# A change to a kernel

A Trainium2 kernel in raw Bass for eight cores. Each change is traced through the code before it is run; then its result is given, and at the end why.

## The inputs

From the reference program:

~~~python
D_MODEL = 2048
BATCH = 8
SEQ = 2048
DEPTH = 1
HEAD_DIM = 128
N_HEADS_SB = 8
N_HEADS_FOX = 8
D_SB = N_HEADS_SB * HEAD_DIM
D_FOX = N_HEADS_FOX * HEAD_DIM
D_FF = -(-8 * D_MODEL // (3 * 256)) * 256
Q_BLOCK = 128
RMS_EPS = 1e-6
SPLIT_SIZES = (D_SB, D_SB, D_SB, D_FOX, D_FOX, D_FOX, N_HEADS_FOX, D_MODEL, D_MODEL)
SPLIT_POINTS = (D_SB, 2 * D_SB, 3 * D_SB,
                3 * D_SB + D_FOX, 3 * D_SB + 2 * D_FOX, 3 * D_SB + 3 * D_FOX,
                3 * D_SB + 3 * D_FOX + N_HEADS_FOX,
                3 * D_SB + 3 * D_FOX + N_HEADS_FOX + D_MODEL)
D_IN = 3 * D_SB + 3 * D_FOX + N_HEADS_FOX + 2 * D_MODEL
kernel_name = "hybrid_stickbreak_forgetting_gated_block"
def setup_inputs(seed: int = 0) -> dict:
    key = jax.random.key(seed)
    ks = jax.random.split(key, 14)
    f32 = jnp.float32
    def dense(k, fan_in, fan_out):
        return jax.random.normal(k, (DEPTH, fan_in, fan_out), f32) * (fan_in ** -0.5)
    def gain(k):
        return 1.0 + 0.02 * jax.random.normal(k, (DEPTH, D_MODEL), f32)
    return {
        "x": jax.random.normal(ks[0], (BATCH, SEQ, D_MODEL), f32),
        "norm_mix_pre": gain(ks[1]),
        "norm_mix_post": gain(ks[2]),
        "w_in": dense(ks[3], D_MODEL, D_IN),
        "b_forget": 3.0 + 0.1 * jax.random.normal(ks[4], (DEPTH, N_HEADS_FOX), f32),
        "w_branch_sb": dense(ks[5], D_SB, D_MODEL),
        "w_branch_fox": dense(ks[6], D_FOX, D_MODEL),
        "w_out": dense(ks[7], D_MODEL, D_MODEL),
        "norm_ffn_pre": gain(ks[8]),
        "norm_ffn_post": gain(ks[9]),
        "w_ffn_gate": dense(ks[10], D_MODEL, D_FF),
        "w_ffn_up": dense(ks[11], D_MODEL, D_FF),
        "w_ffn_down": dense(ks[12], D_FF, D_MODEL),
    }
~~~

## The kernel

This version passes the check below. Parts that the changes do not touch are left out, as marked.

~~~python
import itertools
import numpy as np
import ml_dtypes
from contextlib import ExitStack
import concourse.bass as bass
import concourse.mybir as mybir
from concourse.bass_utils import run_bass_kernel_spmd
F32 = mybir.dt.float32
BF16 = mybir.dt.bfloat16
AF = mybir.ActivationFunctionType
ALU = mybir.AluOpType
D = 2048
S = 2048
NH = 8
DH = 128
DFF = 5632
DIN = 10248
KC = D // 128
FC = DFF // 128
NB = S // 128
NCH = S // 512
EPS = 1e-6
# ... lines 23 to 28 left out
class Res:
    __slots__ = ("name", "w", "rs")
    def __init__(self, name):
        self.name = name
        self.w = None
        self.rs = {}
# ... lines 35 to 39 left out
class Eng:
    def __init__(self, kb, name):
        self.kb = kb
# ... lines 43 to 48 left out
    def wait(self, ev):
        sem, val = ev
        if self.waited.get(sem, 0) >= val:
            return
        self.prog.append(("w", sem, val))
        self.waited[sem] = val
    def tick(self):
        if self.count >= EPOCH:
            self.sem = self.kb.new_sem("e_" + self.name)
            self.own_sems.add(self.sem)
            self.count = 0
        self.count += 1
        return (self.sem, self.count)
    def replay(self, eng):
        for it in self.prog:
            if it[0] == "w":
                eng.wait_ge(it[1], it[2])
            else:
                _, calls, sem, inc = it
# ... lines 68 to 74 left out
class KB:
# ... lines 76 to 84 left out
    def new_sem(self, name):
        self.nsem += 1
        return self.stack.enter_context(self.nc.semaphore(f"{name}_{self.nsem}"))
    def dsem(self, name):
        return DSem(self.new_sem("d_" + name))
    @staticmethod
    def _deps(reads, writes):
        evs = []
        for r in reads:
            if r.w is not None:
                evs.append(r.w)
        for r in writes:
            if r.w is not None:
                evs.append(r.w)
            for s, v in r.rs.items():
                evs.append((s, v))
        return evs
    @staticmethod
    def _commit(ev, reads, writes):
        s, v = ev
        for r in reads:
            if r.rs.get(s, 0) < v:
                r.rs[s] = v
        for r in writes:
            r.w = ev
            r.rs = {}
    def op(self, E, meth, kw, reads=(), writes=()):
        return self.group(E, [(meth, kw)], reads, writes)
    def group(self, E, calls, reads=(), writes=()):
        for ev in self._deps(reads, writes):
            if E is self.pe and ev[0] in E.own_sems:
                continue
            E.wait(ev)
        ev = E.tick()
        E.prog.append(("o", list(calls), ev[0], 1))
        self._commit(ev, reads, writes)
        return ev
    def dma(self, Q, ds, out, in_, reads=(), writes=(), gate=()):
        for r in gate:
            if r.w is not None:
                Q.wait(r.w)
        return self.dma_multi(Q, ds, [(out, in_)], reads, writes)
    def turn(self, Q, ds, out, in_, reads=(), writes=()):
        return self.dma_multi(Q, ds, [(out, in_)], reads, writes, "dma_start_transpose")
    def dma_multi(self, Q, ds, pairs, reads=(), writes=(), meth="dma_start"):
        for ev in self._deps(reads, writes):
            Q.wait(ev)
        Q.prog.append(("o", [(meth, dict(out=o, in_=i)) for o, i in pairs], ds.sem, 16))
        ds.count += 16 * len(pairs)
        ev = (ds.sem, ds.count)
        self._commit(ev, reads, writes)
        return ev
class Alloc:
# ... lines 138 to 147 left out
    def release(self, m):
        keep = []
        for it in self.live:
            (self.dead if it[0] >= m else keep).append(it)
        self.live = keep
        self.top = m
    def kill(self, res):
        keep = []
        for it in self.live:
            (self.dead if it[2] is res else keep).append(it)
        self.live = keep
    def register(self, off, end, res):
        for (o, e, r) in self.dead:
            if o < end and off < e:
                evs = list(r.rs.items())
                if r.w is not None:
                    evs.append(r.w)
                for s_, v in evs:
                    if res.rs.get(s_, 0) < v:
                        res.rs[s_] = v
        self.live.append((off, end, res))
    def alloc(self, name, shape, dtype):
        nbytes = int(np.prod(shape[1:])) * (2 if dtype == BF16 else 4)
        off = (self.top + 63) // 64 * 64
        assert off + nbytes <= self.LIMIT, f"SBUF overflow allocating {name}: {off + nbytes - self.LIMIT} over"
        self.top = off + nbytes
        self.last_off = off
        self.last_end = off + nbytes
        self.n += 1
        return self.nc.alloc_sbuf_tensor_at(f"{name}_{self.n}", shape, dtype, offset=off)
class Filler:
    def __init__(self, items, total):
        self.items = list(items)
        self.n = len(self.items)
        self.total = max(1.0, float(total))
        self.done = 0.0
        self.out = 0
    def tick(self, w=1.0):
        self.done += w
        want = min(self.n, int(self.n * self.done / self.total + 1e-6))
        while self.out < want:
            self.items[self.out]()
            self.out += 1
    def burst(self, k):
        while k > 0 and self.out < self.n:
            self.items[self.out]()
            self.out += 1
            k -= 1
    def flush(self):
        self.burst(self.n)
class Slot:
    def __init__(self, kb, name, shape, dtype, dma=False):
        self.t = kb.al.alloc(name, shape, dtype)
        self.r = Res(name)
        kb.al.register(kb.al.last_off, kb.al.last_end, self.r)
        self.ds = kb.dsem(name) if dma else None
        self.kb = kb
        self.name = name
        self.off = kb.al.last_off
    def view(self, shape, dtype):
        kb = self.kb
        kb.al.n += 1
        return kb.nc.alloc_sbuf_tensor_at(f"{self.name}_v{kb.al.n}", shape, dtype, offset=self.off)
def build_nc(debug=None, upto=99):
    nc = bass.Bass("TRN2", target_bir_lowering=False)
    G = {}
    G["xT"] = nc.dram_tensor("xT", [D, S], F32, kind="ExternalInput").ap()
    G["xq"] = nc.dram_tensor("xq", [NCH, 128, KC, 512], F32, kind="ExternalInput").ap()
    G["wqkv_t"] = nc.dram_tensor("wqkv_t", [48, 128, KC, 128], F32, kind="ExternalInput").ap()
    G["wf_t"] = nc.dram_tensor("wf_t", [128, KC, 8], F32, kind="ExternalInput").ap()
    G["wg_t"] = nc.dram_tensor("wg_t", [32, 128, KC, 128], F32, kind="ExternalInput").ap()
    G["wb_t"] = nc.dram_tensor("wb_t", [KC, 128, 2 * NH, 128], F32, kind="ExternalInput").ap()
    G["wo_t"] = nc.dram_tensor("wo_t", [KC, 128, KC, 128], F32, kind="ExternalInput").ap()
    G["wgu_s"] = nc.dram_tensor("wgu_s", [FC // 2, 2, 128, 4096], F32, kind="ExternalInput").ap()
    G["wfd_t"] = nc.dram_tensor("wfd_t", [KC, 128, FC, 128], F32, kind="ExternalInput").ap()
    G["gains_d"] = nc.dram_tensor("gains", [128, 4 * KC], F32, kind="ExternalInput").ap()
    G["bf_d"] = nc.dram_tensor("bfg", [128, 128], F32, kind="ExternalInput").ap()
    G["cbf_d"] = nc.dram_tensor("cbf", [128, 4 * 128], BF16, kind="ExternalInput").ap()
    G["cf_d"] = nc.dram_tensor("cf32", [128, 2 * 128], F32, kind="ExternalInput").ap()
    G["outT"] = nc.dram_tensor("outT", [D, S], F32, kind="ExternalOutput").ap()
    G["OTs"] = nc.dram_tensor("OTs", [2 * NH, DH, S], BF16).ap()
# ... lines 229 to 234 stand in the diff
    G["dbg"] = None
    if debug is not None:
        G["dbg"] = {k: nc.dram_tensor("dbg_" + k, shp, dt, kind="ExternalOutput").ap()
                    for k, (shp, dt) in debug.items()}
    with ExitStack() as top:
        arena = top.enter_context(nc.sbuf_tensor("arena", [128, 212736], mybir.dt.uint8))
        kb = KB(nc, top)
        kb.al = Alloc(nc)
        banks = []
        pairs = []
        for i in range(4):
            t = top.enter_context(nc.psum_tensor(f"ps{i}", [128, 1024], F32))
            r = (Res(f"ps{2 * i}"), Res(f"ps{2 * i + 1}"))
            pairs.append((t, r))
            banks.append((t[:, 0:512], r[0]))
            banks.append((t[:, 512:1024], r[1]))
        _emit(nc, kb, banks, pairs, G, upto)
        with nc.Block() as block:
            @block.sync
            def _(e):
                kb.sp.replay(e)
            @block.tensor
            def _(e):
                kb.pe.replay(e)
            @block.scalar
            def _(e):
                kb.act.replay(e)
            @block.vector
            def _(e):
                kb.dve.replay(e)
            @block.gpsimd
            def _(e):
                kb.pool.replay(e)
    return nc
def _emit(nc, kb, banks, pairs, G, upto):
    PE, ACT, DVE, POOL, SP = kb.pe, kb.act, kb.dve, kb.pool, kb.sp
    al = kb.al
    xT = G["xT"]
    wqkv_t, wf_t, wg_t, wb_t, wo_t = G["wqkv_t"], G["wf_t"], G["wg_t"], G["wb_t"], G["wo_t"]
    wfd_t = G["wfd_t"]
    gains_d, bf_d, cbf_d, cf_d, outT = G["gains_d"], G["bf_d"], G["cbf_d"], G["cf_d"], G["outT"]
    xq = G["xq"]
    OTs, mixs, hs, ffs, dbg = G["OTs"], G["mixs"], G["hs"], G["ffs"], G["dbg"]
    final_events = []
    cbf = Slot(kb, "cbf", [128, 4 * 128], BF16, dma=True)
# ... lines 280 to 282 left out
    ones_bf = cbf.t[:, 0:128]
    nstrict_bf = cbf.t[:, 128:256]
    nincl_bf = cbf.t[:, 256:384]
    ident_bf = cbf.t[:, 384:512]
    tri_f = cf.t[:, 0:128]
    ones_f = cf.t[:, 128:256]
    TH = 1024
    rstd2 = Slot(kb, "rstd2", [128, TH], F32)
    rstdm = Slot(kb, "rstdm", [128, TH], F32)
    m_u = al.mark()
    uT = Slot(kb, "uT", [128, KC, S], BF16)
    uR = [[Res(f"uT{c}_{j}") for j in range(4)] for c in range(NCH)]
    for r_ in sum(uR, []):
        al.register(uT.off, uT.off + KC * S * 2, r_)
    m_w = al.mark()
    biasT = Slot(kb, "biasT", [128, NCH, NH, NB], F32)
    def finish():
        last = {}
        for sem, val in final_events:
            last[sem] = max(val, last.get(sem, 0))
        for ev in last.items():
            SP.wait(ev)
    def rstd_from_banks(bank_ids, dst_t, dst_r, col0, tmp):
        for i, bi in enumerate(bank_ids):
            bt, br = banks[bi]
            sl = slice(col0 + i * 512, col0 + (i + 1) * 512)
            kb.op(DVE, "tensor_scalar", dict(out=tmp.t[:, 0:512], in0=bt[:, :], scalar1=1.0 / D, scalar2=EPS,
                                             op0=ALU.mult, op1=ALU.add), writes=[br, tmp.r])
            kb.op(ACT, "activation", dict(out=tmp.t[:, 0:512], in_=tmp.t[:, 0:512], func=AF.Ln), writes=[tmp.r])
            kb.op(ACT, "activation", dict(out=dst_t[:, sl], in_=tmp.t[:, 0:512], func=AF.Exp, scale=-0.5),
                  reads=[tmp.r], writes=[dst_r])
# ... lines 314 to 319 left out
    NW = 6
    wbf = [Slot(kb, f"wbf{j}", [128, KC, 128], BF16, dma=True) for j in range(NW)]
    wseq = [(kind, i, j) for i in range(NH) for kind in range(2) for j in (1, 2, 0)]
    ring = banks[2:5]
    pring = banks[0:2]
    bSO = banks[5]
    cnt = {"r": 0, "p": 0, "o": 0, "so": 0, "w": 0}
    def take():
        b_ = ring[cnt["r"] % 3]
        cnt["r"] += 1
        return b_
    def ptake():
        b_ = pring[cnt["p"] % 2]
        cnt["p"] += 1
        return b_
    def load_w(upto_n, after=()):
        while cnt["w"] < min(len(wseq), upto_n):
# ... lines 337 to 339 left out
            dst = wbf[n % NW]
            kb.dma(POOL, dst.ds, dst.t[:, :, :], wqkv_t[kind * 24 + j * 8 + i], writes=[dst.r], gate=after)
    def mk_qkv(par):
        sets = []
        for kind in range(2):
# ... lines 345 to 347 left out
            sets.append((q_, k_, v_))
            for sl in (q_, k_, v_):
                sl.c = [Res(f"{sl.name}c{c}") for c in range(NCH)]
                for r_ in sl.c:
                    al.register(sl.off, sl.off + (NB * 260 if sl is v_ else 2 * S), r_)
            kb.op(POOL, "memset", dict(ap=v_.t[:, :, 128:130], constant=1.0), writes=v_.c)
        return sets
    def rs_of(q):
        sl = (rstdm, rstd2)[q // 2]
        return sl.t[:, (q % 2) * 512:(q % 2) * 512 + 512], sl.r
    def evict(dst_ap, dst_r, bank, tc, kind):
        bt, br_ = bank
        rs, rr = rs_of(tc)
        if kind == 0:
            kb.op(DVE, "scalar_tensor_tensor", dict(out=dst_ap, in0=bt, scalar=SCALE, in1=rs, op0=ALU.mult,
                                                    op1=ALU.mult), reads=[rr], writes=[br_, dst_r])
        elif kind == 1:
            kb.op(DVE, "tensor_tensor", dict(out=dst_ap, in0=bt, in1=rs, op=ALU.mult), reads=[rr], writes=[br_, dst_r])
        else:
            cs = rcol.t[:, 4 * tc:4 * tc + 4].unsqueeze(2).broadcast_to([128, 4, 128])
            kb.op(DVE, "tensor_tensor", dict(out=dst_ap, in0=bt, in1=cs, op=ALU.mult), reads=[rcol.r],
                  writes=[br_, dst_r])
    def proj_tile(n, tc):
        kind, i, j = wseq[n]
        w = wbf[n % NW]
        dst = qkv[i % 2][kind][j]
        st_ = {}
        def half(hf_):
            def f():
                if hf_ == 0:
                    st_["b"] = ptake()
                bt, br_ = st_["b"]
                ks = range(8 * hf_, 8 * hf_ + 8)
                kb.group(PE, [("matmul", dict(out=bt[:, :], lhsT=w.t[:, k, :],
                                              rhs=uT.t[:, k, tc * 512:(tc + 1) * 512],
                                              start=(k == 0), stop=(k == KC - 1))) for k in ks],
                         reads=[w.r] + uR[tc], writes=[br_])
                if hf_ == 1:
                    evict(dst.t[:, tc * 512:(tc + 1) * 512], dst.c[tc], (bt[:, :], br_), tc, j)
            return f
        def vhalf(hf_):
            def f():
                if hf_ == 0:
                    st_["b"] = ptake()
                bt, br_ = st_["b"]
                for a in (2 * hf_, 2 * hf_ + 1):
                    t0 = tc * 512 + a * 128
                    kb.group(PE, [("matmul", dict(out=bt[:, a * 128:(a + 1) * 128], lhsT=uT.t[:, k, t0:t0 + 128],
                                                  rhs=w.t[:, k, :], start=(k == 0), stop=(k == KC - 1)))
                                  for k in range(KC)],
                             reads=[w.r] + uR[tc], writes=[br_])
                if hf_ == 1:
                    evict(dst.t[:, 4 * tc:4 * tc + 4, 0:128], dst.c[tc], (bt.rearrange("p (a b) -> p a b", a=4), br_), tc, j)
# ... lines 401 to 414 left out
    def norm_piece(tc, j):
        bt, br = banks[6 + tc % 2]
# ... lines 417 to 429 left out
        sl = (rstdm, rstd2)[tc // 2]
        rstd_from_banks([6 + tc % 2], sl.t, sl.r, (tc % 2) * 512, tmp1)
    def norm_col(tc):
        rs, rr = rs_of(tc)
        bt, br = banks[4]
# ... lines 435 to 482 left out
    load_w(2, after=[xs[1].r])
    load_w(3, after=[xs[3].r])
    load_w(4, after=[xs[5].r])
    load_w(5, after=[xs[7].r])
# ... lines 487 to 489 left out
        for it in t_:
# ... lines 491 to 506 left out
    for it in seq:
# ... lines 508 to 525 left out
    NKE, NWT = 6, 11
    Wb = [Slot(kb, f"W{i}", [128, 512], BF16) for i in range(4)]
    WT = [Slot(kb, f"WT{i}", [128, 4, 128], BF16, dma=True) for i in range(NWT)]
    be = [Slot(kb, f"be{i}", [128, 512], BF16) for i in range(NKE)]
# ... lines 530 to 538 left out
    for qb in range(NB):
        hi = (qb + 1) * 128
        n = hi
        while hi > 0:
            lo = max(0, hi - 512)
# ... lines 544 to 548 left out
    def sb_A(g, par, qb, n, lo, hi):
        qT, kT, V = qkv[par][0]
        w = hi - lo
        b_, k_, i_, w_, wt = be[g % NKE], ke[g % NKE], In[0], Wb[g % 4], WT[g % NWT]
# ... lines 553 to 558 left out
        kb.group(PE, calls, reads=[qT.c[qb // 4], cbf.r] + kT.c[lo // 512:(hi - 1) // 512 + 1], writes=[zr])
# ... lines 560 to 563 left out
    def sb_S(g, qb, n, lo, hi):
        w = hi - lo
        b_, k_, i_, w_, wt = be[g % NKE], ke[g % NKE], In[0], Wb[g % 4], WT[g % NWT]
# ... lines 567 to 573 left out
    def sb_B(g, hh, par, qb, n, lo, hi):
# ... lines 575 to 578 left out
        nb = (hi - lo) // 128
# ... lines 580 to 593 left out
    def acc(j):
        bt, br_ = banks[6 + j // 2]
# ... lines 596 to 605 left out
        kb.group(PE, calls, reads=[kT.c[b // 4], qT.c[c], cbf.r], writes=[rz])
# ... lines 607 to 620 left out
        kb.group(PE, calls, reads=[V.c[b // 4], p.r], writes=brs)
# ... lines 622 to 647 left out
    def tiles(ns, tcs, then=None):
        out = []
        for n in ns:
            kind, _, j = wseq[n]
# ... lines 652 to 675 left out
    def at(off, name, shape, dtype, dma=False):
        al.top = off
        end = off + int(np.prod(shape[1:])) * (2 if dtype == BF16 else 4)
        for o, e, r in al.live:
            assert not (o < end and off < e), (name, r.name)
        return Slot(kb, name, shape, dtype, dma=dma)
    def gate_tile(w, tc, bi):
        bt, br_ = banks[bi]
        def half(hf_):
            def f():
                kb.group(PE, [("matmul", dict(out=bt[:, :], lhsT=w.t[:, k, :], rhs=uT.t[:, k, tc * 512:(tc + 1) * 512],
                                              start=(k == 0), stop=(k == KC - 1)))
                              for k in range(8 * hf_, 8 * hf_ + 8)], reads=[w.r] + uR[tc], writes=[br_])
            return f
        return [half(0), half(1)]
    def load_A(c):
        for j, src in ((0, wg_t[c]), (1, wg_t[KC + c]), (2, wb_t[c])):
            dst = wg[c % 2][j]
            kb.dma(POOL, dst.ds, dst.t[:, :, :], src, writes=[dst.r])
    wob = G["wob"]
    wob_ds = kb.dsem("wob")
# ... lines 697 to 699 left out
    for i in range(NH):
# ... lines 701 to 704 left out
        fl = Filler(items, 2 * 22)
# ... lines 706 to 752 left out
    for sl in [OT1] + wg[0] + wg[1]:
# ... lines 754 to 758 left out
    NQ = S // 512
    mix_res = [[Res(f"mix{c}_{q}") for q in range(NQ)] for c in range(KC)]
    h_res = [[Res(f"h{c}_{q}") for q in range(NQ)] for c in range(KC)]
    ff_res = [[Res(f"ff{c}_{q}") for q in range(NQ)] for c in range(KC)]
# ... lines 763 to 768 left out
    def at(off_kb, name, shape, dtype, dma=False):
        return at_b(base + int(off_kb * 1024), name, shape, dtype, dma=dma)
    def drop(*slots):
        for s_ in slots:
            al.kill(s_.r)
    stores = {}
    def st2(sl, kind="p"):
        key = sl.name.replace("mh", "fl") if kind == "p" else sl.name
        if (key, kind) not in stores:
            stores[(key, kind)] = kb.dsem("st_" + kind + key)
        return stores[(key, kind)]
    def stat_mm(bi, sq_ap, sq_res, c):
        sb_t, sb_r = banks[bi]
# ... lines 782 to 788 left out
    for rr in mgR:
        for r_ in rr:
            al.register(merged.off, merged.off + KC * TH * 2, r_)
    WO = 156.75
    named = {}
    def sat(off, name, shape, dtype):
        sl = at(off, name, shape, dtype)
        if name not in named:
            named[name] = kb.dsem(name)
        sl.ds = named[name]
# ... lines 799 to 815 left out
    nb = {"a": 0, "w": 0}
    def P5(hf, filler):
        for c in range(KC):
            wgs, wgf, wb = wg[c % 2]
            first = hf == 0 and c == 0
# ... lines 821 to 827 left out
            def gates(tc):
                q = 2 * hf + tc
                tsl = slice(q * 512, (q + 1) * 512)
# ... lines 831 to 834 left out
            def gpost(tc):
                rs, rr = rs_of(2 * hf + tc)
# ... lines 837 to 880 left out
    def load_wo(c):
        dst = wo[nb["w"] % 3]
        nb["w"] += 1
        kb.dma(SP, dst.ds, dst.t[:, :, :], wob[c], reads=[wob_r], writes=[dst.r])
    def WOUT(hf, filler, bset):
        pend = []
# ... lines 887 to 889 left out
        for c in range(KC):
            w = wo[(w0 + c) % 3]
            parts = [range(0, 12), range(12, 16)] if c == 0 else [range(0, 16)]
            bb = [banks[bset[(n + tc) % len(bset)]] for tc in range(2)]
            for ks in parts:
                for tc in range(2):
                    bt, br_ = bb[tc]
# ... lines 897 to 902 left out
            for tc in range(2):
                bt, br_ = bb[tc]
# ... lines 905 to 918 left out
    def hpass_items(hf, sbank0, xh, mh, sqh):
        jobs = [(c, tc) for c in range(KC) for tc in range(2)]
        NJ = len(jobs)
# ... lines 922 to 925 left out
        def load(n):
            if n < NJ:
                c, tc, q, tsl = where(n)
# ... lines 929 to 931 left out
        def make(n):
            c, tc, q, tsl = where(n)
# ... lines 934 to 943 left out
        def stat(n):
            c, tc, q, tsl = where(n)
# ... lines 946 to 948 left out
            def f():
                LA = 2 if len(xh) < 7 else 5
                if n == 0:
                    for x_ in range(LA):
                        load(x_)
                load(n + LA)
                if n < NJ:
                    make(n)
                if 1 <= n <= NJ:
                    square(n - 1)
                if 3 <= n:
                    stat(n - 3)
# ... lines 961 to 965 left out
    FORM_B = {1: 0, 5: 1, 2: 2, 3: 3, 4: 4, 6: 5, 7: 6}
    def u2_items(hf, Ft, FR, hb):
# ... lines 968 to 973 left out
        def mk(k):
            def f():
                if len(hb) > 1:
                    load(k + 1)
                pr = hb[k % len(hb)]
                for i, sl in enumerate(pr):
                    r = k + 8 * i
                    kb.op(DVE, "scalar_tensor_tensor",
                          dict(out=sl.t[:, :], in0=sl.t[:, :], scalar=gains.t[:, 2 * KC + r:2 * KC + r + 1],
                               in1=rstd2.t[:, :], op0=ALU.mult, op1=ALU.mult),
                          reads=[gains.r, rstd2.r], writes=[sl.r])
                B11, B12 = pr[0].t[:, 0:512], pr[0].t[:, 512:1024]
                B21, B22 = pr[1].t[:, 0:512], pr[1].t[:, 512:1024]
                rr = [pr[0].r, pr[1].r]
                for p, a_, b_, op in ((1, B11, B22, ALU.add), (5, B22, None, None), (2, B11, None, None),
                                      (3, B12, B22, ALU.subtract), (4, B21, B11, ALU.subtract),
                                      (6, B11, B12, ALU.add), (7, B21, B22, ALU.add)):
                    dst = Ft.t[:, FORM_B[p], k, :]
                    if b_ is None:
                        kb.op(ACT, "activation", dict(out=dst, in_=a_, func=AF.Copy), reads=rr, writes=[FR[FORM_B[p]]])
                    else:
                        kb.op(DVE, "tensor_tensor", dict(out=dst, in0=a_, in1=b_, op=op), reads=rr,
                              writes=[FR[FORM_B[p]]])
                if len(hb) == 1:
                    load(k + 1)
            return f
# ... lines 1000 to 1003 left out
        for i, r_ in enumerate(FR):
            al.register(Ft.off + 8192 * i, Ft.off + 8192 * (i + 1), r_)
        return Ft, FR
    nofill = Filler([], 1)
    N0 = 12
    FORM_A = {1: (0, 3, ALU.add), 5: (0, 1, ALU.add), 2: (2, 3, ALU.add), 3: (0, None, None), 4: (3, None, None),
# ... lines 1010 to 1018 left out
    def pre_make(j):
        for x, p in enumerate(PORD):
            a_, b_, op = FORM_A[p]
            dst = pf[(7 * j + x) % 6]
# ... lines 1023 to 1032 left out
    fl = Filler([(lambda j: (lambda: pre_make(j // 2) if j % 2 == 1 else None))(j) for j in range(2 * N0)], 2 * N0)
# ... lines 1034 to 1046 left out
    xh = [sat(WO + 2 * i, f"xh{i}", [128, 512], F32) for i in range(4)]
# ... lines 1048 to 1051 left out
    fl = Filler(hp0[:-1], 30)
# ... lines 1053 to 1062 left out
    for r_ in sum(uR, []):
# ... lines 1064 to 1068 left out
    F = [mkF(0, "F0"), None]
# ... lines 1070 to 1072 left out
    dring_ds = [kb.dsem(f"formd{i}") for i in range(8)]
    def mk_dring():
        out = [at(92 + 2 * i, f"formd{i}", [128, 8, 128], BF16) for i in range(8)]
        for sl, ds in zip(out, dring_ds):
# ... lines 1077 to 1086 left out
    for si, seg in enumerate(segs):
# ... lines 1088 to 1109 left out
    def load_stage(s_, now):
        m, i, hs_ = sets[s_]
        sl = stage[slot_of[s_]]
        kb.dma(SP, sl.ds, sl.t[:, :, :].rearrange("p a b -> p (a b)"), wgu_s[i, m], writes=[sl.r])
        ready[s_] = now + (4 if len(hs_) == 2 else 7)
    def produce(now, most):
        while npr[1] < len(prodD):
            s_, p = prodD[npr[1]]
            if not freeD or use_at[(s_, p)] > now + 16 or (s_ > nS[0] and now < dring_from[0]):
                break
            npr[1] += 1
            j = freeD.pop(0)
            dst = dring[j]
            held[(s_, p)] = (dst, j)
            kb.dma(SP, dst.ds, dst.t[:, :, :].rearrange("p a b -> p (a b)"), fd[sets[s_][1], PORD.index(p)],
                   reads=[fd_res[sets[s_][1]][PORD.index(p)]], writes=[dst.r])
        k_ = 0
        while npr[0] < len(prodS):
# ... lines 1128 to 1132 left out
            j = freeS.pop(0)
            sl, dst = stage[slot_of[s_]], formw[j]
            held[(s_, p)] = (dst, j)
            a_, b_, op = FORM_A[p]
            o = dst.t[:, :, :].rearrange("p a b -> p (a b)")
            if b_ is None:
                kb.op(ACT, "activation", dict(out=o, in_=sl.t[:, a_, :], func=AF.Copy), reads=[sl.r], writes=[dst.r])
            else:
                k_ += 1
                kb.op(DVE, "tensor_tensor", dict(out=o, in0=sl.t[:, a_, :], in1=sl.t[:, b_, :], op=op),
                      reads=[sl.r], writes=[dst.r])
            if p == PORD[-1]:
                if s_ == nS[1] - 1:
                    drop(stage[1])
# ... lines 1147 to 1154 left out
    fl = Filler(u2_items(0, F[0][0], F[0][1], hb) + pre_items, KC - 1)
    WOUT(1, fl, [0, 1, 2, 3])
    fl.flush()
    al.kill(merged.r)
    for rr in mgR:
        for r_ in rr:
            al.kill(r_)
    drop(*wo, *hb[0], *hb[1], *mixst, *sqm, tmpB)
    sg = [at(164 + 2 * i, f"sg{i}", [128, 512], F32) for i in range(4)] + [None] * 4
    hb1 = [[at(172 + 4 * j, f"hbx{j}", [128, TH], F32, dma=True) for j in range(2)]]
    snap = [[at(180 + 6 * h + 2 * j, f"sn{h}_{j}", [128, 512], F32) for j in range(3)] for h in range(2)]
    aout = [at(192 + i, f"ao{i}", [128, 512], BF16, dma=True) for i in range(4)]
    xh = [sat(108 + 2 * i, f"xh{i}", [128, 512], F32) for i in range(7)]
# ... lines 1168 to 1171 left out
    def evict_gu(s_, p, h):
        m, i, hs_ = sets[s_]
        par = (s_ % 2) if len(hs_) == 1 else h
        bi = par
        P, R, X = banks[0 + bi], banks[2 + bi], banks[4 + (h if len(hs_) == 2 else 0)]
        sn = snap[par]
        if p in (5, 2, 1):
            src = {5: P, 2: R, 1: X}[p]
            dst = sn[{1: 0, 2: 1, 5: 2}[p]]
            kb.op(ACT, "activation", dict(out=dst.t[:, :], in_=src[0][:, :], func=AF.Copy), writes=[src[1], dst.r])
            if p == 1:
                for j in (1, 2):
                    kb.op(POOL, "tensor_tensor", dict(out=sn[0].t[:, :], in0=sn[0].t[:, :], in1=sn[j].t[:, :],
# ... lines 1185 to 1189 left out
        if m == 0:
            if p in (3, 4):
                kb.op(ACT, "activation", dict(out=g.t[:, :], in_=src[0][:, :], func=AF.Silu), writes=[src[1], g.r])
            else:
                kb.op(DVE, "tensor_tensor", dict(out=g.t[:, :], in0=src[0][:, :], in1=sn[0].t[:, :], op=ALU.add),
# ... lines 1195 to 1199 left out
        if p in (3, 4):
            kb.op(DVE, "tensor_tensor", dict(out=ao.t[:, :], in0=src[0][:, :], in1=g.t[:, :], op=ALU.mult),
                  reads=[g.r], writes=[src[1], ao.r])
        else:
            tp = sn[2 if p == 6 else 1]
            kb.op(DVE, "tensor_tensor", dict(out=tp.t[:, :], in0=src[0][:, :], in1=sn[0].t[:, :], op=ALU.add),
                  reads=[sn[0].r], writes=[src[1], tp.r])
            kb.op(DVE, "tensor_tensor", dict(out=ao.t[:, :], in0=tp.t[:, :], in1=g.t[:, :], op=ALU.mult),
# ... lines 1208 to 1210 left out
        kb.dma(SP, ao.ds, ad[f, :, q * 512:(q + 1) * 512], ao.t[:, :], reads=[ao.r], writes=[a_res[f][q]])
    def gu_step(n):
        s_, p = steps[n]
        m, i, hs_ = sets[s_]
        w, j = held.pop((s_, p))
        for h in hs_:
            par = (s_ % 2) if len(hs_) == 1 else h
            P, R, X = banks[0 + par], banks[2 + par], banks[4 + (h if len(hs_) == 2 else 0)]
            bt, br_ = {5: P, 3: P, 6: P, 2: R, 4: R, 7: R, 1: X}[p]
            Ft, FR = F[h]
            fi = FORM_B[p]
            kb.group(PE, [("matmul", dict(out=bt[:, :], lhsT=w.t[:, k, :], rhs=Ft.t[:, fi, k, :],
                                          start=(p in (5, 2, 1) and k == 0), stop=(k == 7),
                                          skip_group_check=(p in (3, 4, 6, 7)))) for k in range(8)],
                     reads=[w.r, FR[fi]], writes=[br_])
            evict_gu(s_, p, h)
        (freeD if is_d[s_] else freeS).append(j)
        if n == seg_end[0] - 1:
            drop(*dring)
# ... lines 1230 to 1232 left out
    hp1 = hpass_items(1, 6, xh, mh, sqh)
    nA = seg_end[0]
    fl = Filler(hp1, int(nA * 0.55))
    fl2 = None
    for n in range(nA):
        gu_step(n)
        if fl.out < fl.n:
            fl.tick()
        else:
            if fl2 is None:
                drop(*xh, *mh, *sqh, tmpH[0])
                F[1] = mkF(108, "F1")
                fl2 = Filler(u2_items(1, F[1][0], F[1][1], hb1), nA - n - 6)
            fl2.tick()
    fl2.flush()
    drop(*hb1[0])
    for i in range(4):
        sg[4 + i] = at(172 + 2 * i, f"sg{4 + i}", [128, 512], F32)
    for n in range(seg_end[0], seg_end[1]):
        gu_step(n)
    al.kill(F[0][0].r)
    for r_ in F[0][1]:
        al.kill(r_)
    wd = [at(11 * i, f"wd{i}", [128, FC, 128], BF16, dma=True) for i in range(2)]
    NSL = 17
    F1_ORDER = (5, 2, 1, 3, 4, 6, 7)
    a_off = [22 + 8 * i for i in range(4)] + [108 + 8 * FORM_B[p] for p in F1_ORDER] + [56 + 8 * i for i in range(6)]
# ... lines 1260 to 1268 stand in the diff
               reads=[a_res[4 * gi + i][2 * hf + j] for i in range(4) for j in range(2)], writes=[sl.r])
    for n in range(seg_end[1], seg_end[2]):
# ... lines 1271 to 1277 stand in the diff
        if j == 0:
            al.kill(F[1][0].r)
        if s_ == len(sets) - 1:
            al.kill(F[1][1][FORM_B[p]])
            i = 4 + F1_ORDER.index(p)
            mk_as(i)
            load_a(0, i)
    drop(stage[0], *dring, *formw, *sg, *snap[0], *snap[1], *aout)
    for i in range(11, NSL):
        mk_as(i)
    wd.append(at(164, "wd2", [128, FC, 128], BF16, dma=True))
    ffst = [at(175 + 2 * i, f"ffst{i}", [128, 512], F32, dma=True) for i in range(2)]
# ... lines 1290 to 1347 stand in the diff
                                          rhs=sl.t[:, j, tc * 512 + lo:tc * 512 + lo + w],
# ... lines 1349 to 1469 stand in the diff
    s = np.arange(128)[None, :]
    cb = np.concatenate([
        np.ones((128, 128)),
        np.where(s >= j, NEG, 0.0),
        np.where(j > s, NEG, 0.0),
        np.eye(128),
    ], axis=1).astype(ml_dtypes.bfloat16)
    cfm = np.concatenate([(j <= s).astype(np.float32), np.ones((128, 128), np.float32)], axis=1)
    return np.ascontiguousarray(cb), np.ascontiguousarray(cfm)
def make_in_maps(inputs, cores):
    cb, cfm = _consts()
    g = np.stack([np.asarray(inputs[k], np.float32)[0] for k in
                  ("norm_mix_pre", "norm_mix_post", "norm_ffn_pre", "norm_ffn_post")])
    gains = np.ascontiguousarray(g.reshape(4, KC, 128).transpose(2, 0, 1).reshape(128, 4 * KC))
    bfg = np.ascontiguousarray(np.broadcast_to(
        np.tile(np.asarray(inputs["b_forget"], np.float32)[0], NB)[None, :], (128, 128)))
    def tiles(w):
        w = np.asarray(w, np.float32)
        K_, N_ = w.shape
        return np.ascontiguousarray(w.reshape(K_ // 128, 128, N_ // 128, 128).transpose(2, 1, 0, 3))
    def quads(w):
        K_, N_ = w.shape
        t = w.reshape(2, K_ // 256, 128, N_ // 256, 2, 128).transpose(3, 2, 4, 0, 1, 5)
        return np.ascontiguousarray(t).reshape(N_ // 256, 128, -1)
    w_in = np.asarray(inputs["w_in"], np.float32)[0]
    wb = np.concatenate([tiles(np.asarray(inputs["w_branch_sb"], np.float32)[0]),
                         tiles(np.asarray(inputs["w_branch_fox"], np.float32)[0])], axis=2)
    shared = {
# ... lines 1498 to 1504 left out
        "wfd_t": tiles(np.asarray(inputs["w_ffn_down"], np.float32)[0]),
        "gains": gains, "bfg": bfg, "cbf": cb, "cf32": cfm,
# ... lines 1507 to 1509 left out
    for b in cores:
# ... lines 1511 to 1513 left out
        maps.append(m)
    return maps
def kernel(**inputs):
# ... lines 1517 to 1519 left out
    out = np.stack([np.ascontiguousarray(np.asarray(r["outT"], np.float32).T) for r in res.results])
    return out
~~~

## The check

Each version is built for the chip and then run in the instruction-level simulator with its race detector on. The run must end, and the outputs must be finite and agree with the reference within bounds. A version can fail by a data race, a semaphore race, a deadlock, NaN or inf, wrong values, a read of memory that it has not written, or a refusal by the build. The simulator fills memory that was never written with NaN and refuses most reads of bytes that still belong to an earlier tile.

## Change 1, to the kernel above

~~~diff
--- before.py
+++ after.py
@@ -229,6 +229,7 @@
     G["mixs"] = nc.dram_tensor("mixs", [D, S], F32).ap()
     G["hs"] = nc.dram_tensor("hs", [D, S], F32).ap()
     G["wob"] = nc.dram_tensor("wob", [KC, 128, KC, 128], BF16).ap()
+    G["wdb"] = nc.dram_tensor("wdb", [KC, 128, FC, 128], BF16).ap()
     G["fd"] = nc.dram_tensor("fd", [12, 7, 128, 1024], BF16).ap()
     G["ad"] = nc.dram_tensor("ad", [FC, 128, S], BF16).ap()
     G["ffs"] = nc.dram_tensor("ffs", [D, S], F32).ap()
@@ -1260,9 +1261,17 @@
     asl = [at(a_off[i], f"as{i}", [128, 4, TH], BF16, dma=True) for i in range(4)] + [None] * (NSL - 4)
     def mk_as(i):
         asl[i] = at(a_off[i], f"as{i}", [128, 4, TH], BF16, dma=True)
-    def load_wd(n, c):
-        dst = wd[n % 3]
-        kb.dma(POOL, dst.ds, dst.t[:, :, :], wfd_t[c], writes=[dst.r])
+    dseq = [(c, (0, 1)) for c in range(KC)] + [(c, (2,)) for c in range(KC)] + [(c, (3,)) for c in range(KC)]
+    wdb = G["wdb"]
+    wdb_r = [Res(f"wdb{c}") for c in range(KC)]
+    def load_wd(n):
+        if n < KC:
+            kb.dma(POOL, wd[n % 3].ds, wd[n % 3].t[:, :, :], wfd_t[n], writes=[wd[n % 3].r])
+        elif n < len(dseq):
+            kb.dma(ACT, st2(wd[n % 3], "l"), wd[n % 3].t[:, :, :], wdb[dseq[n][0]], reads=[wdb_r[dseq[n][0]]],
+                   writes=[wd[n % 3].r])
+    def keep_wd(n):
+        kb.dma(ACT, st2(wd[n % 3], "s"), wdb[n], wd[n % 3].t[:, :, :], reads=[wd[n % 3].r], writes=[wdb_r[n]])
     def load_a(hf, gi):
         sl = asl[(11 * hf + gi) % NSL]
         kb.dma(SP, sl.ds, sl.t[:, :, :], ad[4 * gi:4 * gi + 4, :, hf * TH:(hf + 1) * TH].rearrange("f p t -> p f t"),
@@ -1271,7 +1280,7 @@
         gu_step(n)
         j = n - seg_end[1]
         if j in (40, 64):
-            load_wd(j // 64, j // 64)
+            load_wd(j // 64)
         if j in (88, 104, 120, 136):
             load_a(0, (j - 88) // 16)
         s_, p = steps[n]
@@ -1290,58 +1299,43 @@
     sqf = [at(179 + i, f"sqf{i}", [128, 512], BF16) for i in range(2)]
     fll = [at(181 + 2 * i, f"fl{i}", [128, 512], F32, dma=True) for i in range(5)]
     hll = [at(104 + 2 * i if i < 2 else 187 + 2 * i, f"hl{i}", [128, 512], F32, dma=True) for i in range(5)]
-    rstd3 = rstdm
-    load_wd(2, 2)
+    tmpD = at(54, "tmpD", [128, 512], F32)
+    load_wd(2)
     for gi in range(0, 6):
         load_a(1, gi)
-    def final_items(jobs, tail):
+    def final_items(jobs):
         NJ = len(jobs)
         LA = len(hll) - 1
-        n0, h0 = nb["f"], nb["h"]
-        nb["h"] += NJ
-        if not tail or jobs[0][1] == 2:
-            nb["f"] += NJ
+        n0 = nb["f"]
+        nb["f"] += NJ
         def load(n):
             if n < NJ:
-                c, q, lo, w = jobs[n]
-                tsl = slice(q * 512 + lo, q * 512 + lo + w)
-                hh_ = hll[(h0 + n) % len(hll)]
-                kb.dma(SP, hh_.ds, hh_.t[:, 0:w], hs[c * 128:(c + 1) * 128, tsl], reads=[h_res[c][q]], writes=[hh_.r])
-                if q < 3:
-                    ff_ = fll[(n0 + n) % len(fll)]
-                    kb.dma(SP, ff_.ds, ff_.t[:, 0:w], ffs[c * 128:(c + 1) * 128, tsl], reads=[ff_res[c][q]],
-                           writes=[ff_.r])
+                c, q = jobs[n]
+                tsl = slice(q * 512, (q + 1) * 512)
+                hh_, ff_ = hll[(n0 + n) % len(hll)], fll[(n0 + n) % len(fll)]
+                kb.dma(SP, hh_.ds, hh_.t[:, :], hs[c * 128:(c + 1) * 128, tsl], reads=[h_res[c][q]], writes=[hh_.r])
+                kb.dma(SP, ff_.ds, ff_.t[:, :], ffs[c * 128:(c + 1) * 128, tsl], reads=[ff_res[c][q]], writes=[ff_.r])
         def start():
             for n in range(LA):
                 load(n)
         def mk(n):
             def f():
-                c, q, lo, w = jobs[n]
-                tsl = slice(q * 512 + lo, q * 512 + lo + w)
-                hh_ = hll[(h0 + n) % len(hll)]
-                if q < 3:
-                    ff_ = fll[(n0 + n) % len(fll)]
-                    ft, fr = ff_.t[:, 0:w], ff_.r
-                else:
-                    ft, fr = ffb.t[:, c, lo:lo + w], ffR[c][lo // 256]
-                col = (q % 2) * 512 + lo
-                kb.op(DVE, "tensor_tensor", dict(out=ft, in0=ft, in1=rstd3.t[:, col:col + w], op=ALU.mult),
-                      reads=[rstd3.r], writes=[fr])
-                kb.op(DVE if tail else POOL, "tensor_tensor", dict(out=ft, in0=ft, in1=hh_.t[:, 0:w], op=ALU.add),
-                      reads=[hh_.r], writes=[fr])
-                if not tail:
-                    ev = kb.dma(POOL, st2(ff_), outT[c * 128:(c + 1) * 128, tsl], ft, reads=[fr])
-                elif q < 3:
-                    ev = kb.dma(ACT, st2(ff_, "a"), outT[c * 128:(c + 1) * 128, tsl], ft, reads=[fr])
-                else:
-                    ev = kb.dma(ACT, st_out, outT[c * 128:(c + 1) * 128, tsl], ft, reads=[fr])
-                final_events.append(ev)
+                c, q = jobs[n]
+                hh_, ff_ = hll[(n0 + n) % len(hll)], fll[(n0 + n) % len(fll)]
+                rs = rstdm.t[:, q * 512:q * 512 + 512] if q < 2 else rstd2.t[:, 0:512]
+                kb.op(DVE, "tensor_tensor", dict(out=ff_.t[:, :], in0=ff_.t[:, :], in1=rs, op=ALU.mult),
+                      reads=[(rstdm if q < 2 else rstd2).r], writes=[ff_.r])
+                kb.op(POOL, "tensor_tensor", dict(out=ff_.t[:, :], in0=ff_.t[:, :], in1=hh_.t[:, :], op=ALU.add),
+                      reads=[hh_.r], writes=[ff_.r])
+                final_events.append(kb.dma(POOL, st2(ff_), outT[c * 128:(c + 1) * 128, q * 512:(q + 1) * 512],
+                                           ff_.t[:, :], reads=[ff_.r]))
                 load(n + LA)
             return f
-        return start, [mk(n) for n in range(NJ)]
-    st_out = kb.dsem("st_out")
-    nb.update(f=0, h=0, d=0, m=0)
-    def down_mm(hf, wdc, bt, br_, tc, gis, lo=0, w=512):
+        return [start] + [mk(n) for n in range(NJ)]
+    nb.update(f=0, d=0, m=0)
+    hold_c = KC - 3
+    def down_mm(n, bt, br_, q, gis, lo=0, w=512):
+        wdc, hf, tc = wd[n % 3], q // 2, q % 2
         for gi in gis:
             sl = asl[(11 * hf + gi) % NSL]
             kb.group(PE, [("matmul", dict(out=bt[:, 0:w], lhsT=wdc.t[:, 4 * gi + j, :],
@@ -1349,121 +1343,132 @@
                                           start=(gi + j == 0), stop=(gi == 10 and j == 3))) for j in range(4)],
                      reads=[wdc.r, sl.r], writes=[br_])
     pend = []
-    def stat_w(bi, sf, c, lo, w):
+    def stat_w(bi, sf, lo, w, first, last):
         sb_t, sb_r = banks[bi]
-        first, last = (hold_c if w < 512 else 0), (hold_c - 1 if bi == 7 and hold_c < KC and w == 512 else KC - 1)
-        kb.op(PE, "matmul", dict(out=sb_t[:, lo:lo + w], lhsT=ones_bf, rhs=sf.t[:, 0:w], start=(c == first),
-                                 stop=(c == last)), reads=[sf.r, cbf.r], writes=[sb_r])
-    def down_ev(hf, c, tc, bt, br_, lo=0, w=512):
+        kb.op(PE, "matmul", dict(out=sb_t[:, lo:lo + w], lhsT=ones_bf, rhs=sf.t[:, 0:w], start=first, stop=last),
+              reads=[sf.r, cbf.r], writes=[sb_r])
+    def down_ev(c, q, bt, br_, lo=0, w=512):
         fs, sf = ffst[nb["m"] % 2], sqf[nb["m"] % 2]
         nb["m"] += 1
-        q = 2 * hf + tc
         kw = dict(in_=bt[:, 0:w], func=AF.Copy, scale=gains.t[:, 3 * KC + c:3 * KC + c + 1])
         if q == 3:
             kb.op(ACT, "activation", dict(out=ffb.t[:, c, lo:lo + w], **kw), reads=[gains.r],
                   writes=[br_] + ffR[c][lo // 256:(lo + w) // 256])
         else:
             kb.op(ACT, "activation", dict(out=fs.t[:, :], **kw), reads=[gains.r], writes=[br_, fs.r])
+        kb.op(ACT, "activation", dict(out=sf.t[:, 0:w], in_=bt[:, 0:w], func=AF.Square), writes=[br_, sf.r])
+        if q < 3:
             kb.dma(ACT, fs.ds, ffs[c * 128:(c + 1) * 128, q * 512:(q + 1) * 512], fs.t[:, :],
                    reads=[fs.r], writes=[ff_res[c][q]])
-        kb.op(ACT, "activation", dict(out=sf.t[:, 0:w], in_=bt[:, 0:w], func=AF.Square), writes=[br_, sf.r])
         if pend:
             stat_w(*pend.pop(0))
-        pend.append((6 + tc if w == 512 else 6 - lo // 256, sf, c, lo, w))
-    def bank():
-        b_ = banks[nb["d"] % 6]
+        if w < 512:
+            pend.append((6 - lo // 256, sf, lo, w, c == hold_c, c == KC - 1))
+        else:
+            pend.append((6 + q % 2, sf, 0, 512, c == 0, c == (hold_c - 1 if q == 3 else KC - 1)))
+    def bank(m=6):
+        b_ = banks[nb["d"] % m]
         nb["d"] += 1
         return b_
+    def rstd_part(lo):
+        bt, br = banks[7]
+        b2, r2 = banks[6 - lo // 256]
+        tm = tmpD.t[:, 0:256]
+        kb.op(DVE, "tensor_scalar", dict(out=tm, in0=bt[:, lo:lo + 256], scalar1=1.0 / D, scalar2=EPS,
+                                         op0=ALU.mult, op1=ALU.add), writes=[br, tmpD.r])
+        kb.op(DVE, "scalar_tensor_tensor", dict(out=tm, in0=b2[:, lo:lo + 256], scalar=1.0 / D, in1=tm, op0=ALU.mult,
+                                                op1=ALU.add), writes=[r2, tmpD.r])
+        kb.op(ACT, "activation", dict(out=tm, in_=tm, func=AF.Ln), writes=[tmpD.r])
+        kb.op(ACT, "activation", dict(out=rstd2.t[:, 512 + lo:768 + lo], in_=tm, func=AF.Exp, scale=-0.5),
+              reads=[tmpD.r], writes=[rq3[lo // 256]])
+    rq3 = [Res("rq3a"), Res("rq3b")]
+    st_out = kb.dsem("st_out")
+    hg = []
+    def load_hg(gs):
+        for g_ in gs:
+            off = (156, 108, 181, 189)[g_]
+            sl = at(off, f"hg{g_}", [128, 4, 512], F32)
+            sl.ds = (fll if g_ < 2 else hll)[g_ % 2].ds
+            hg.append(sl)
+            kb.dma(SP, sl.ds, sl.t[:, :, :], hs[512 * g_:512 * g_ + 512, 1536:2048].rearrange("(a p) t -> p a t", p=128),
+                   reads=[h_res[c_][3] for c_ in range(4 * g_, 4 * g_ + 4)], writes=[sl.r])
+    def tail_items(lo):
+        def mk(g_):
+            def f():
+                cs = slice(4 * g_, 4 * g_ + 4)
+                ft = ffb.t[:, cs, lo:lo + 256]
+                rr = [ffR[c_][lo // 256] for c_ in range(4 * g_, 4 * g_ + 4)]
+                rs = rstd2.t[:, 512 + lo:768 + lo].unsqueeze(1).broadcast_to([128, 4, 256])
+                kb.op(DVE, "tensor_tensor", dict(out=ft, in0=ft, in1=rs, op=ALU.mult), reads=[rq3[lo // 256]], writes=rr)
+                kb.op(DVE, "tensor_tensor", dict(out=ft, in0=ft, in1=hg[g_].t[:, :, lo:lo + 256], op=ALU.add),
+                      reads=[hg[g_].r], writes=rr)
+                final_events.append(kb.dma(ACT, st_out, outT[512 * g_:512 * g_ + 512, 1536 + lo:1792 + lo]
+                                           .rearrange("(a p) t -> p a t", p=128), ft, reads=rr))
+            return f
+        return [mk(g_) for g_ in range(4)]
     ALLG = range(11)
-    for hf in range(2):
-        early = {0: 4, 1: 6}[hf]
-        hold_c = KC - 3 if hf == 1 else KC
-        if hf == 1:
-            fin_s, fin_i = final_items([(c, tc, 0, 512) for c in range(KC) for tc in range(2)], False)
-            fl = Filler(fin_i, 11)
-            fin_s()
-        else:
-            fl = nofill
-        for c in range(hold_c):
-            n = KC * hf + c
-            wdc = wd[n % 3]
-            if c < 2:
-                if c == 0:
-                    bb = [[bank(), bank()] for _ in range(2)]
-                    for c2 in range(2):
-                        for tc in range(2):
-                            down_mm(hf, wd[(n + c2) % 3], *bb[c2][tc], tc, range(0, early))
-                for tc in range(2):
-                    down_mm(hf, wdc, *bb[c][tc], tc, range(early, 11))
-                    down_ev(hf, c, tc, *bb[c][tc])
+    fl = nofill
+    bb = {}
+    for n, (c, qs) in enumerate(dseq):
+        if n == 2 * KC + hold_c:
+            break
+        early = {0: 4, KC: 6}.get(n - c, 0)
+        if c == 0 and early:
+            for c2 in range(2):
+                for q in qs:
+                    bb[(c2, q)] = bank()
+                    down_mm(n + c2, *bb[(c2, q)], q, range(0, early))
+        for q in qs:
+            if (c, q) in bb:
+                b_ = bb.pop((c, q))
+                down_mm(n, *b_, q, range(early, 11))
             else:
-                b2 = [bank(), bank()]
-                for tc in range(2):
-                    down_mm(hf, wdc, *b2[tc], tc, ALLG)
-                    down_ev(hf, c, tc, *b2[tc])
-            if n + 3 < 2 * KC:
-                load_wd(n + 3, (n + 3) % KC)
-            fl.tick()
-        if hf == 0:
-            for gi in range(6, 11):
-                load_a(1, gi)
+                b_ = bank()
+                down_mm(n, *b_, q, ALLG)
+            if n == KC - 1 and q == 1:
+                for gi in range(6, 11):
+                    load_a(1, gi)
+            down_ev(c, q, *b_)
+            if q == 0:
+                keep_wd(n)
+        load_wd(n + 3)
+        fl.tick()
+        if n == KC:
             drop(*asl[5:11])
             ffb = at(124, "ffb", [128, KC, 512], F32)
-            ffR = [[Res(f"ffb{c}_{j}") for j in range(2)] for c in range(KC)]
-            for r_ in sum(ffR, []):
-                al.register(ffb.off, ffb.off + KC * 2048, r_)
-            while pend:
+            ffR = [[Res(f"ffb{c_}_{j}") for j in range(2)] for c_ in range(KC)]
+            for c_ in range(KC):
+                for j in range(2):
+                    al.register(ffb.off + 2048 * c_, ffb.off + 2048 * (c_ + 1), ffR[c_][j])
+            rstd_from_banks([6, 7], rstdm.t, rstdm.r, 0, tmpD)
+            fl = Filler(final_items([(c_, q) for c_ in range(KC) for q in range(2)]), 19.5)
+        if n == 2 * KC:
+            rstd_from_banks([6], rstd2.t, rstd2.r, 0, tmpD)
+        if n == 2 * KC + 4:
+            fl.flush()
+            fl = Filler(final_items([(c_, 2) for c_ in range(KC)]), hold_c - 6)
+        if n == 2 * KC + 2:
+            load_hg((0, 1))
+    fl.flush()
+    drop(*fll, *hll[2:])
+    load_hg((2, 3))
+    for lo in (0, 256):
+        for c in range(hold_c, KC):
+            b_ = bank(5)
+            down_mm(2 * KC + c, *b_, 3, ALLG, lo, 256)
+            if lo == 256 and c == hold_c:
                 stat_w(*pend.pop(0))
-            rstd_from_banks([6, 7], rstd3.t, rstd3.r, 0, rstd2)
-    fl.flush()
-    fll += [at(156 + 2 * i, f"flx{i}", [128, 512], F32, dma=True) for i in range(4)]
-    hll += [at(108 + 2 * i, f"hlx{i}", [128, 512], F32, dma=True) for i in range(4)]
-    f0, i0 = final_items([(c_, 2, 0, 512) for c_ in range(KC)], True)
-    f0()
-    subs = [(0, 0, 512), (1, 0, 256), (1, 256, 256)]
-    work = []
-    def step(k):
-        while k > 0 and work:
-            work.pop(0)()
-            k -= 1
-    def rstd_part(bi, lo, w, col):
-        bt, br = banks[bi]
-        kb.op(DVE, "tensor_scalar", dict(out=rstd2.t[:, 0:w], in0=bt[:, lo:lo + w], scalar1=1.0 / D, scalar2=EPS,
-                                         op0=ALU.mult, op1=ALU.add), writes=[br, rstd2.r])
-        if w < 512:
-            b2, r2 = banks[6 - lo // 256]
-            kb.op(DVE, "scalar_tensor_tensor", dict(out=rstd2.t[:, 0:w], in0=b2[:, lo:lo + w], scalar=1.0 / D,
-                                                    in1=rstd2.t[:, 0:w], op0=ALU.mult, op1=ALU.add),
-                  writes=[r2, rstd2.r])
-        kb.op(ACT, "activation", dict(out=rstd2.t[:, 0:w], in_=rstd2.t[:, 0:w], func=AF.Ln), writes=[rstd2.r])
-        kb.op(ACT, "activation", dict(out=rstd3.t[:, col:col + w], in_=rstd2.t[:, 0:w], func=AF.Exp, scale=-0.5),
-              reads=[rstd2.r], writes=[rstd3.r])
-    for si, (tc, lo, w) in enumerate(subs):
-        for c in range(hold_c, KC):
-            b_ = banks[nb["d"] % 5]
-            nb["d"] += 1
-            down_mm(1, wd[(KC + c) % 3], b_[0], b_[1], tc, ALLG, lo, w)
-            if si > 0 and c == hold_c:
-                while pend:
-                    stat_w(*pend.pop(0))
-                rstd_part(6 + subs[si - 1][0], subs[si - 1][1], subs[si - 1][2], (512 * (si - 1), 512)[si - 1 > 0])
-                if si == 1:
-                    work += i0
-                else:
-                    f1, i1 = final_items([(c_, 3, 0, 256) for c_ in range(KC)], True)
-                    work += [f1] + i1
-                    step(1)
-            down_ev(1, c, tc, *b_, lo, w)
-            if si > 0:
-                step(5 if si == 1 else 4)
-    step(99)
+                rstd_part(0)
+                tail = tail_items(0)
+            down_ev(c, 3, *b_, lo, 256)
+            if lo == 256:
+                tail.pop(0)()
+    tail[0]()
     while pend:
         stat_w(*pend.pop(0))
-    rstd_part(7, 256, 256, 768)
-    f1, i1 = final_items([(c_, 3, 256, 256) for c_ in range(KC)], True)
-    f1()
-    work += i1
-    step(99)
+    rstd_part(256)
+    for it in tail_items(256):
+        it()
     finish()
 def _consts():
     j = np.arange(128)[:, None]
~~~

### Trace

1. The hunks in order.
 - Hunk 1: new DRAM tensor `wdb`, BF16.
 - Hunk 2: `dseq` (16 + 16 + 16 passes), `load_wd(n)` on POOL or ACT, `keep_wd` storing `wd` to `wdb`, semaphores `st2(..., "l")` and `"s"`.
 - Hunk 3: call form of `load_wd`.
 - Hunk 4: `tmpD` at 54 KiB, `final_items` rewritten with one counter `n0`, `down_mm` taking `n` and `q`.
 - Hunk 5: `stat_w`, `down_ev`, `bank(m)`, `rstd_part`, `rq3`, `load_hg` with four 8 KiB tiles borrowing `fll[...]`/`hll[...]` semaphores, `tail_items`, the new main loop and the tail.

2. Does `tmpD` fit? `a_off` covers 22 to 54, 108 to 164 and 56 to 104 KiB. `hll[0:2]` take 104 to 108. F[0] (0 to 56) is killed and lies in `dead`. 54 to 56 is free.

3. Do `ffb` and `hg` land on live bytes? `asl[5..10]` sit at 124, 108, 132, 140, 148, 156; `asl[4]` sits at 116. After `drop(*asl[5:11])`, `ffb` is 124 to 156, `hg0` 156 to 164, `hg1` 108 to 116. The second half uses slots 11 to 16 and 0 to 4, so no dropped tile is needed. `hg2` is 181 to 189 and `hg3` 189 to 197, over `fll` and `hll[2:]`, dropped just before. Bytes close.

4. Who writes `wdb` before it is read? At pass n < 16, after q = 0, `keep_wd(n)` stores on ACT and writes `wdb_r[n]`. `load_wd(16)` is issued at n = 13 and reads `wdb[0]`, with a wait on that store. `wd[n % 3]` carries the store as a reader, so the reload of pass n+3 waits for it and for PE. The last `load_wd` is n = 44, giving 47. Passes 45 to 47 remain in three slots for the tail. Closed.

5. Statistics banks. At n = 16 the down_ev of (0, q2) pops the pending (15, q1) statistic, then `rstd_from_banks([6, 7])` runs. At n = 32, (0, q3) pops (15, q2) and bank 6 is read. Bank 7 for q = 3 starts at the pop of n = 33 and stops at c = 12, popped by the first tail eviction. Banks 6 and 5 then take columns 0 and 256 for c = 13 to 15; `bank(5)` keeps product tiles in 0 to 4. In `rstd_part`, each DVE instruction has one PSUM tensor. The sums close.

6. `rstd2` columns 512 to 1023 are written under `rq3`, which has no history. The earlier readers are DVE in `u2_items(1)`. At n = 32 ACT writes `rstd2.r`, waiting on those readers, before `rstd_part` on the same ACT queue. Ordered.

7. The borrowed semaphores: is any other DMA in flight on them when `hg` loads are issued? First filler: `[start] + 32` items = 33, total 19.5, installed after the tick of n = 16, so ticks run from n = 17. At n = 34 the tick is the 18th: int(33 * 18 / 19.5) = 30 items out, that is `start` and mk(0) to mk(28). With LA = 4 and `load(n + LA)` in each, mk(26) issued load(30) and mk(27) issued load(31). n0 = 0, so load(30) targets `fll[0]` and load(31) targets `fll[1]`. mk(30) and mk(31), which wait on them, are not yet emitted.

8. Then `if n == 2 * KC + 2: load_hg((0, 1))`, with `sl.ds = (fll if g_ < 2 else hll)[g_ % 2].ds`, so `hg0` uses `fll[0].ds` and `hg1` uses `fll[1].ds`. On SP the stream is: hll load 31, fll[1] load 31 (+16 on `fll[1].ds`), hg0 (+16 on `fll[0].ds`), hg1 (+16 on `fll[1].ds`). What does SP wait for before hg1? Its reads are `h_res[4..7][3]`, written much earlier. Its region 108 to 116 carries dead accesses of `asl[6]` (last read by PE at n = 15) and older tiles. None of these is the arrival of load(31); `fll[1].r` is not among its dependencies. Nothing orders the two DMAs.

9. Counts: before load(31), `fll[1].ds` had seen jobs 1, 6, 11, 16, 21 and 26, six loads, 96. Load(31) makes 112 and hg1 128. mk(31)'s DVE multiply waits for `fll[1].ds` >= 112. With both in flight, that value can be reached with increments of hg1 standing in for missing ones of load(31). The Trainium skill's DMA page describes this case: two DMAs in flight on one semaphore let the wait pass before the earlier has landed, and queue order does not give completion order. `fll[0].ds` is alike: six loads before load(30), then 112 for load(30) and 128 for hg0.

10. Could an SP wait for load(30) or load(31) come in between? Load(31) waits for the job 26 store on `fll[1]`; that chain covers jobs up to 26 only. An SP wait that covers load(31), through job 31's add and store, occurs only when `hll[1]` and `fll[1]` are next loaded, in the second filler, after n = 36. Nothing closes it.

11. Are hg2 and hg3 the same? The second filler has n0 = 32, so `hll[0]` last holds job 13 and `hll[1]` job 14. hg2's region covers `fll[0..3]`, whose dead readers include the stores of jobs 13 and 14. Those stores follow the adds that waited for the `hll` loads, so SP is ordered for hg2, and for hg3 behind it. These are clean; only the early pair lacks a chain.

12. Other shared semaphore: `st_out` collects all tail stores, and only `finish` waits, at the largest value, which needs every increment. Sound.

13. Weighing: layout, data flow, banks and `wdb` ordering hold, and no cyclic wait appears. The one fault is the reuse of `fll[0].ds` and `fll[1].ds` by hg0 and hg1 while loads 30 and 31 are unconfirmed; hg1 follows load(31) by only one other DMA on the SP queue. The forecast is that the race detector reports a wait on `fll[1].ds` or `fll[0].ds` that different increments can meet.

Verdict before the run: it fails with a semaphore race (chance of passing: 14 in 100).

### Result

The version failed with a semaphore race.

~~~text
SemaphoreRace: SP (I-4000) increments semaphore 228:d_fl0_129 from 112 to 128 and is not ordered after DVE (I-40521)'s wait for it >= 112, which can be met by SP (I-3991) (incremented it to 112) and also by this update: on hardware the wait may pass after either.
~~~

## Trying a fix

Steps 7 to 10 found it: SP I-3991 is load(30), making `fll[0].ds` 112, I-4000 is `hg0` making 128, and DVE I-40521 is the multiply of mk(30). The first two borrowed groups need semaphores already at rest; `hg1` on `fll[1].ds` has the same slip.

~~~diff
--- before.py
+++ after.py
@@ -1389,5 +1389,5 @@
             off = (156, 108, 181, 189)[g_]
             sl = at(off, f"hg{g_}", [128, 4, 512], F32)
-            sl.ds = (fll if g_ < 2 else hll)[g_ % 2].ds
+            sl.ds = (asl[10], asl[6], hll[0], hll[1])[g_].ds
             hg.append(sl)
             kb.dma(SP, sl.ds, sl.t[:, :, :], hs[512 * g_:512 * g_ + 512, 1536:2048].rearrange("(a p) t -> p a t", p=128),
~~~

`asl[10]` lay at 156 and `asl[6]` at 108, so the `hg0` and `hg1` loads already wait for their last PE reads, which follow the only loads on those semaphores. Slots 6 and 10 are not refilled in the second half. No semaphore or byte is added; `hg2` and `hg3` stay ordered through the stores of jobs 13 and 14. What remains is a fault in the tail that this race hid. Chance of passing: 85 in 100.

The patched version passed the check.

The run confirms that moving `hg0` and `hg1` to the semaphores of `asl[10]` and `asl[6]` is enough; the patched version was not run on a chip. It cures the fault: `hg0` and `hg1` now raise semaphores whose only earlier load SP has already waited for through the PE reads, and the patch adds no wait. `hg2` and `hg3` still borrow `hll` semaphores; the stores of jobs 13 and 14 order them, so no other place needs mending. That the SP numbers are load(30) and `hg0` is read from the counts.

## Why change 1 failed

The rule: a wait that a further update can also meet is a race when that update is ordered neither after the wait nor after the increments that the wait counted. The early landing in step 9 could make a chip multiply stale `fll[0]` bytes: real harm, likely, not run. Before the change every tile that the final pass loaded had its own semaphore for its loads, and `_deps` on that tile made each reload wait for the last use of that tile, which had itself waited for the load before.

The trace in hindsight. Steps 7 to 10 decided it. Step 9 followed `fll[1]` first and called `fll[0].ds` alike; the message names the latter. The `fll[1]` pair is the same fault, unnamed by the message, and the patched version removes it as well. Step 11's finding that hg2 and hg3 are ordered follows from the code; the patched version leaves those two as they were and passes. That pass agrees with steps 2 to 6 and 12 as far as the simulator tests them.

To carry over. When a new DMA borrows another tile's semaphore, count that tile's loads already issued at that point and check that the issuing queue waits, directly or through a chain, for the full count of the last one or for its consumer; a dependency on the new tile's own bytes supplies that only where those bytes belonged to the tile whose semaphore is borrowed, or lead to that load's completion or its consumer.
